# A change to a kernel

A Trainium2 kernel in Tile for eight cores. Each change is traced through the code before it is run; then its result is given, and at the end why.

## The inputs

From the reference program:

~~~python
D_MODEL = 1024
BATCH = 1
SEQ = 256
DEPTH = 2
GRID_W = 64
CTX_LEN = 256
D_MIX = D_MODEL
NA_HEADS = 8
NA_HEAD_DIM = 64
NA_WIDTH = NA_HEADS * NA_HEAD_DIM
NA_KR = 8
NA_KC = 16
DN_HEAD_DIM = 128
DN_WIDTH = D_MIX - NA_WIDTH
DN_HEADS = DN_WIDTH // DN_HEAD_DIM
DN_CONV = 5
DN_CHUNK = 64
ROPE_THETA = 10000.0
D_FF_DENSE = 2816
N_EXPERTS = 8
TOP_K = 2
D_FF_EXPERT = 3584
N_DENSE = (DEPTH + 1) // 2
N_MOE = DEPTH // 2
DEEPNORM_ALPHA = (2.0 * DEPTH) ** 0.25
DEEPNORM_BETA = (8.0 * DEPTH) ** -0.25
P_IN = 3 * NA_WIDTH + 4 * DN_WIDTH + 4 * DN_HEADS
LN_EPS = 1e-5
RMS_EPS = 1e-6
kernel_name = 'hybrid_natten_gdn_moe_diffusion_block'
_drawn_inputs = setup_float32
def setup_float32(seed: int = 0) -> dict:
    key = jax.random.key(0)
    ks = jax.random.split(key, 32)
    f32 = jnp.float32
    D = D_MODEL
    def nrm(k, shape, s):
        return jax.random.normal(k, shape, f32) * s
    dt = jnp.exp(jax.random.uniform(ks[9], (DEPTH, 2, DN_HEADS), f32, math.log(1e-3), math.log(1e-1)))
    return {
        'x': nrm(ks[0], (BATCH, SEQ, D), 1.0),
        'c': nrm(ks[1], (BATCH, D), 1.0),
        'ctx': nrm(ks[2], (BATCH, CTX_LEN, D), 1.0),
        'c_ctx': nrm(ks[3], (D,), 1.0),
        'w_mod': nrm(ks[4], (DEPTH, D, 6 * D), 0.5 * D ** -0.5),
        'b_mod': nrm(ks[5], (DEPTH, 6 * D), 0.02),
        'w_in': nrm(ks[6], (DEPTH, D, P_IN), D ** -0.5),
        'dn_conv_w': nrm(ks[7], (DEPTH, DN_CONV, 3 * DN_WIDTH), DN_CONV ** -0.5),
        'dn_a_log': jnp.log(jax.random.uniform(ks[8], (DEPTH, 2, DN_HEADS), f32, 1.0, 16.0)),
        'dn_dt_bias': dt + jnp.log(-jnp.expm1(-dt)),
        'dn_norm_g': 1.0 + nrm(ks[10], (DEPTH, DN_HEAD_DIM), 0.02),
        'na_rpb': nrm(ks[11], (DEPTH, NA_HEADS, 2 * NA_KR - 1, 2 * NA_KC - 1), 0.1),
        'na_out_g': 1.0 + nrm(ks[12], (DEPTH, NA_WIDTH), 0.02),
        'w_out': nrm(ks[13], (DEPTH, D_MIX, D), DEEPNORM_BETA * D_MIX ** -0.5),
        'ln1_g': 1.0 + nrm(ks[14], (DEPTH, D), 0.02),
        'ln1_b': nrm(ks[15], (DEPTH, D), 0.02),
        'ln2_g': 1.0 + nrm(ks[16], (DEPTH, D), 0.02),
        'ln2_b': nrm(ks[17], (DEPTH, D), 0.02),
        'ffn_w_gate': nrm(ks[18], (N_DENSE, D, D_FF_DENSE), D ** -0.5),
        'ffn_w_up': nrm(ks[19], (N_DENSE, D, D_FF_DENSE), D ** -0.5),
        'ffn_w_down': nrm(ks[20], (N_DENSE, D_FF_DENSE, D), DEEPNORM_BETA * D_FF_DENSE ** -0.5),
        'moe_router': nrm(ks[21], (N_MOE, D, N_EXPERTS), D ** -0.5),
        'moe_w_gate': nrm(ks[22], (N_MOE, N_EXPERTS, D, D_FF_EXPERT), D ** -0.5),
        'moe_w_up': nrm(ks[23], (N_MOE, N_EXPERTS, D, D_FF_EXPERT), D ** -0.5),
        'moe_w_down': nrm(ks[24], (N_MOE, N_EXPERTS, D_FF_EXPERT, D), DEEPNORM_BETA * D_FF_EXPERT ** -0.5),
    }
def setup_float32(seed=0):
    import zlib
    import numpy as np
    out = dict(_drawn_inputs(seed))
    spreads = {}
    factors = {'b_mod': 3.564, 'dn_a_log': 4.161, 'dn_norm_g': 44.786, 'na_rpb': 8.0, 'na_out_g': 26.511}
    for name, (base, spread) in spreads.items():
        noise = np.random.default_rng([zlib.crc32(name.encode()), seed]).standard_normal(out[name].shape)
        drawn = base * np.exp(spread * noise) if base else spread * noise
        out[name] = __import__('jax').numpy.asarray(drawn.astype(out[name].dtype))
    for name, factor in factors.items():
        out[name] = (out[name] * factor).astype(out[name].dtype)
    return out
def setup_inputs():
    return {k: jnp.asarray(v).astype(jnp.bfloat16) for k, v in setup_float32(0).items()}
~~~

## The kernel

This version passes the check below. Parts that the changes do not touch are left out, as marked.

~~~python
import math
from contextlib import ExitStack
import ml_dtypes
import numpy as np
import concourse.bass as bass
import concourse.tile as tile
from concourse import mybir
BF = mybir.dt.bfloat16
F32 = mybir.dt.float32
AF = mybir.ActivationFunctionType
OP = mybir.AluOpType
AX = mybir.AxisListType
RG = [list(range(8))]
C8 = ("core_a", "core_b", "hbm")
ALPHA = 4.0 ** 0.25
# ... lines 16 to 27 left out
def _consts():
    i = np.arange(128)
    ident = np.eye(128)
# ... lines 31 to 45 left out
    iota = np.tile(np.arange(256)[None, :], (128, 1))
    cb = np.concatenate([ident, ones, flip, mrev, low, iota], 1).astype(ml_dtypes.bfloat16)
# ... lines 48 to 75 left out
def _body(nc, tc, ins, outs, es):
# ... lines 77 to 79 left out
    V, S, G, T = nc.vector, nc.scalar, nc.gpsimd, nc.tensor
# ... lines 81 to 89 left out
    KB8 = 8192
    WB = 13 * KB8
    def M(name, shape, dt, off):
        return mm.tile(shape, dt, name=name, tag=name, offset=off)
# ... lines 94 to 96 left out
        def tile(self, shape, dt, name=None, tag=None):
            n = int(np.prod(shape[1:])) * (2 if dt == BF else 4)
            off = self.cur
            self.cur += (n + 31) // 32 * 32
            assert self.cur <= self.end, (name, self.cur, self.end)
            return M(name, shape, dt, off)
    NOSYNC = mybir.DependencyInfo(mybir.DependencyClass.NoSync, mybir.DependencyReason.DATA)
    def after(inst, *on):
        for o in on:
            tc.add_manual_dep(inst.ins, o.ins.name, NOSYNC, reason="order on the engine")
        return inst
    EXPLN, EXPTANH, SILU = "natural_log_exp_and_others", "exp_and_others", "silu_and_others"
    def actset(name, *on):
        return after(S.preload_act_table_set(name), *on)
    SYNC = mybir.DependencyInfo(mybir.DependencyClass.Sync, mybir.DependencyReason.DATA)
    def gate(inst, on):
        if on is not None:
            tc.add_manual_dep(inst.ins, on.ins.name, SYNC, reason="order of loads")
        return inst
    def ps(shape, dt=F32, tag="a", bufs=4):
        return pp.tile(shape, dt, name="ps" + tag, tag=tag, bufs=bufs)
    def pn(shape, dt=F32):
        return ps(shape, dt, "n", 2)
    def warm(rhs, n):
        p = ps([128, 512], F32, "n", 2)
        for _ in range(n):
            T.matmul(p[:], ident, rhs, start=True, stop=True)
    def pz_(shape, dt=F32):
        return ps(shape, dt, "b", 2)
    def xchg(out, in_, **pat):
        xchgs([out[:]], [(out[:], in_[:])], **pat)
# ... lines 128 to 138 left out
    cb = cp.tile([128, 1024], BF, name="cb")
# ... lines 140 to 142 left out
    ident = cb[:, 0:128]
    onesb = cb[:, 128:256]
# ... lines 145 to 147 left out
    low, iota = cb[:, 640:768], cb[:, 768:1024]
# ... lines 149 to 156 left out
    e6, e5, e46, one = (ct[:, k:k + 1] for k in range(4))
    actset(EXPTANH)
    wmA, wmB = [None, None], [None, None]
    def load_wmod(l, half, on=None):
# ... lines 161 to 191 left out
        xchg((modB if half else modA)[l], msnd[l, half], repeat="R p c -> S p R c")
# ... lines 193 to 196 left out
    xn_ = xar.tile([128, 4, 1024], BF, name="xnat")
    dma(out=xn_[:, 0:2, :], in_=ins["ctx"][0].rearrange("(t p) f -> p t f", p=128))
    xo_ = xar.tile([64, 1024], BF, name="xonat")
    def load_small_w(l, eng, on=None):
# ... lines 201 to 219 left out
    def load_in_w(l, w, soff, on=None, first=False):
# ... lines 221 to 242 left out
    def load_out_w(l, w, zoff, ooff, on=None):
# ... lines 244 to 257 left out
    vec = {}
    for nm in ("ln1_g", "ln1_b", "ln2_g", "ln2_b"):
        vec[nm] = cp.tile([128, 2, 8], BF, name="v" + nm)
    vec["dng"] = cp.tile([128, 2], BF, name="vdng")
    vec["nag"] = cp.tile([128, 2, 4], BF, name="vnag")
    dngf = cp.tile([128, 2], F32, name="dngf")
    rtr = cp.tile([128, 8, 8], BF, name="rtr")
# ... lines 265 to 284 left out
    def make_dg(l, w, on=None):
        wcf = cp.tile([128, 15], F32, name=f"wcf{l}")
        E = G if l else V
        i_ = E.tensor_copy(wcf[:], w["cv"][:].rearrange("p g j -> p (g j)"))
        if on is not None:
            after(i_, on)
        dg = M(f"dg{l}", [128, 15, 128], BF, WB + 74 * 1024)
        for q in range(15):
            E.tensor_scalar(dg[:, q, :], ident, wcf[:, q:q + 1], None, OP.mult)
        dgs.append(dg)
    def make_rp(w):
        G.tensor_tensor(w["rp"][:], w["rp"][:], mrev.unsqueeze(1).to_broadcast([128, 2, 256]), OP.add)
    ET_ = mybir.EngineType
    pe_order = lambda: tc.manual_schedule(engines={ET_.PE})
    es1 = ExitStack()
    es1.enter_context(pe_order())
    pxs = [ps([128, 2, 512], BF) for k2 in range(4)]
# ... lines 302 to 307 stand in the diff
    hT = M("hT0", [128, 8, 512], BF, 3 * KB8)
    for k in range(8):
        for v in range(2):
            src = pxs[k // 2][:, k % 2, v * 256:(v + 1) * 256]
            dst = hT[:, k, v * 256:(v + 1) * 256]
            if v or k % 4 == 3:
                hev = V.tensor_scalar(dst, src, sc1p[:, k, v:v + 1], mv(0, 0)[:, k, v:v + 1], OP.mult, OP.add)
            else:
                S.activation(dst, src, AF.Identity, scale=sc1p[:, k, v:v + 1], bias=mv(0, 0)[:, k, v:v + 1])
# ... lines 317 to 319 left out
    def b32(ap):
        return ap.unsqueeze(3).to_broadcast([128, 8, 2, 32])
# ... lines 322 to 337 left out
    def mixer(l, w, rhs_all, rhs_lat, lhs_tile, h_own, hook, tset, xres, extra):
        nW = 64 if l == 0 else 32
        early = Arena(WB, WB + 13 * 1024)
        pool = Arena(WB + 13 * 1024, WB + 74 * 1024)
        late = Arena(WB, WB + 13 * 1024)
        nd = lambda nm, shape, dt=BF: pool.tile(shape, dt, name=f"{nm}_{l}")
        ne = lambda nm, shape, dt=BF: early.tile(shape, dt, name=f"{nm}_{l}")
        nl = lambda nm, shape, dt=BF: late.tile(shape, dt, name=f"{nm}_{l}")
        two = lambda nm, shape, dt: [nd(nm + "a", shape, dt), nd(nm + "b", shape, dt)]
        gz = nd("gz", [128, 4, nW], F32)
# ... lines 348 to 351 left out
        dns = nd("dns", [128, 8, nW])
# ... lines 353 to 360 left out
        def proj(g):
# ... lines 362 to 364 left out
            for v in (1, 0):
                e_ = (V.tensor_copy if v else S.copy)(pad[:, g, v, 2:258], p[:, v * 256:(v + 1) * 256])
# ... lines 367 to 375 left out
        e_ = proj(2)
        bg = nd("bg", [128, 2, 2, 2], F32)
        ba5 = ba[:].rearrange("p (v c) w e -> p v c w e", v=2)
        for c in range(2):
            V.tensor_copy(bg[:, :, c, :].unsqueeze(2).unsqueeze(4),
                          ba5[:, :, bass.ds(d * (1 - 2 * c) + c, 1), :, bass.ds(d * 4 + h, 1)])
        bgf = bg[:].rearrange("p v c w -> p (v c) w")
        daf = nd("daf", [128, 2], F32)
        after(V.tensor_copy(daf[:], w["da"][:]), pe_)
        nea = nd("nea", [128, 1], F32)
        after(S.activation(nea[:], daf[:, 1:2], AF.Exp), tset)
        xg = nd("xg", [128, 4], F32)
        V.tensor_scalar(xg[:], bgf[:, :, 1], daf[:, 0:1], None, OP.add)
# ... lines 389 to 391 left out
        after(S.activation(ex[:], ex[:], AF.Exp, scale=-1.0), tset)
        lnx = nd("lnx", [128, 2, 4], F32)
        ln_ = after(S.activation(lnx[:], ex[:], AF.Ln, bias=one), tset)
        beta = nd("beta", [128, 4], F32)
        S.activation(beta[:], lnx[:, 0, :], AF.Exp, scale=-1.0)
        gg = nd("gg", [128, 4], F32)
# ... lines 398 to 405 stand in the diff
            pg = pz_([128, 2, 4])
            T.matmul(pg[:, 0, :], incl, gg[:], start=True, stop=True)
# ... lines 408 to 410 left out
            V.tensor_tensor(gc[:, 2, :], gc[:, 1, :], gc[:, 0, :], OP.subtract)
            egc = nd("egc", [128, 3, 4], F32)
            S.activation(egc[:], gc[:], AF.Exp)
            G_['gc'], G_['egc'] = gc, egc
            pr = G_['pr'] = pz_([128, 4, 128])
            for s in range(4):
                T.matmul(pr[:, s, :], gg[:, s:s + 1].to_broadcast([128, 128]), incl, start=True, stop=True)
# ... lines 418 to 423 stand in the diff
        rp2 = ne("rope2", [128, 2, 2, 128])
        for v in (1, 0):
            uf = us[v][:].rearrange("p s g c -> p (s g c)")
            for c in range(2):
                p = ps([128, 3, 128])
# ... lines 429 to 432 left out
                pf = p[:].rearrange("p g c -> p (g c)")
                th.append(after(S.activation(thts[c][:], pf, AF.Tanh, scale=0.5), t0))
                V.scalar_tensor_tensor(uf[:, bass.ds(c * 384 + d * (384 * (1 - 2 * c)), 384)], thts[c][:], 1.0, pf, OP.add, OP.mult)
# ... lines 436 to 444 stand in the diff
                S_ = cd[:, 512:1024].rearrange("p (s g w c) -> p s g w c", s=2, g=4, w=2)
                r2 = rp2[:].rearrange("p s g (b w c) -> p s (g b) w c", b=2, w=2)
                V.tensor_tensor(rp_[:], us[1][:, :, 0:2, :], C_, OP.mult)
                for w_ in range(2):
                    V.tensor_tensor(r2[:, :, :, w_, :], uu[:, :, :, 1 - w_, :], S_[:, :, :, w_, :], OP.mult)
                V.tensor_tensor(rp_[:], rp_[:], rp2[:], OP.add)
# ... lines 451 to 463 stand in the diff
            own_tokens()
        qT, kT = nd("qT", [64, 512]), nd("kT", [64, 512])
# ... lines 466 to 484 stand in the diff
        V.tensor_scalar(sc[:, 2, :], ss[:, :, 0], 128.0 ** -0.5, None, OP.mult)
        nat = nd("nat", [128, 4, 7, 128])
# ... lines 487 to 489 left out
        src_k = lambda s: us[0][:, s, 1, :] if s < 2 else rp_[:, s - 2, 1, :]
        src_q = lambda s: us[0][:, s, 0, :] if s < 2 else rp_[:, s - 2, 0, :]
        nq = lambda s: 2 if (l == 1 and s < 2) else 3
        def tr_(s):
            n = nq(s)
            V.tensor_scalar(nat[:, s, 0, :], src_k(s), sc[:, 0, s:s + 1], None, OP.mult)
            S.mul(nat[:, s, 1, :], src_k(s), sc[:, 1, s:s + 1])
            if n == 3:
                V.tensor_scalar(nat[:, s, 2, :], src_q(s), sc[:, 2, s:s + 1], None, OP.mult)
            p = ps([128, 3, 128], BF)
            for q in range(n):
                T.transpose(p[:, q, :], nat[:, s, q, :], ident)
# ... lines 502 to 515 left out
        def score(jn):
# ... lines 517 to 526 left out
            V.tensor_reduce(mx[:], p[:, 0:nk * 128], AX.X, OP.max, negate=True)
            S.activation(pb[:, 0:nk * 128], p[:, 0:nk * 128], AF.Exp, bias=mx[:], accum_out=rsum[:])
            V.reciprocal(rsum[:], rsum[:])
            V.tensor_scalar(pb[:, 0:nk * 128], pb[:, 0:nk * 128], rsum[:], None, OP.mult)
        def ptr(jn):
            v, qt = jobs[jn]
            nk, pb = (4 if v else 2), pbs[jn % 2]
            pt = pn([128, 4, 128], BF)
            for q in range(nk):
                T.transpose(pt[:, q, :], pb[:, q * 128:(q + 1) * 128], ident)
            dst = PTl if v == 1 else PTc
            (S.copy if qt else V.tensor_copy)(dst[:, 0:nk, qt * 128:(qt + 1) * 128], pt[:, 0:nk, :])
        def pvm(v):
            p = pn([128, 256])
            nk, dst = (4, PTl) if v == 1 else (2, PTc)
            for q in range(nk):
                T.matmul(p[:], vsb[:, q, :], dst[:, q, :], start=(q == 0), stop=(q == nk - 1))
# ... lines 544 to 549 stand in the diff
                    T.matmul(pz[:, m, :], w["z"][:, k, m * 128:(m + 1) * 128], h_own(k), start=(k == 0), stop=(k == 7))
            V.tensor_scalar(tz[:], pz[:], -44.0, None, OP.max)
            after(S.activation(tz[:], tz[:], AF.Exp, scale=-1.0), t6)
            after(S.activation(tz[:], tz[:], AF.Ln, bias=one), t6)
            S.activation(tz[:], tz[:], AF.Exp, scale=-1.0)
            V.scalar_tensor_tensor(gz[:], tz[:], dngf[:, l:l + 1], pz[:], OP.mult, OP.mult)
        def qgt():
# ... lines 557 to 559 left out
            for s in qs:
                V.tensor_scalar(nat[:, s, 3, :], src_q(s), sc[:, 3, s:s + 1], None, OP.mult)
                T.transpose(p[:, s, :], nat[:, s, 3, :], ident)
            S.copy(tk[:, qs[0]:4, 3, :], p[:, qs[0]:4, :])
# ... lines 564 to 569 left out
        def fill(n=1):
            for _ in range(n):
# ... lines 572 to 574 left out
            f_()
        zgate()
# ... lines 577 to 584 stand in the diff
        kk_(2)
        tr_(0)
        heat(1)
        kk_(3)
        tr_(1)
        heat(1)
        kk_(0)
        heat(1)
        kk_(1)
        heat(2)
# ... lines 595 to 619 left out
        def ev2(na, pa, nb, pb, add=None):
# ... lines 621 to 647 left out
        for q in range(3):
            X = evh("X", mm4((Nl[:, q], Tm[:])))
# ... lines 650 to 658 left out
        xchg(nar, nas, rearrange="R p S f -> S p R f")
        nwT = nd("nwT", [128, 4, 128])
        def wt():
            p = ps([128, 4, 128])
# ... lines 663 to 665 left out
            S.copy(nwT[:, 2:4, :], p[:, 2:4, :])
        Sf = Sb = None
        vns, Sbs, Sfs = two("vn", [128, 128], BF), two("Sb", [128, 128], BF), two("Sf", [128, 128], F32)
        def out_(s, vn, Sb):
            v, c = divmod(s, 2)
            if l == 0 or s >= 2:
                p3 = ps([128, 128])
                T.matmul(p3[:], vn[:], itr[:, s, :], start=True, stop=(s == 0))
                if s:
# ... lines 675 to 681 stand in the diff
            if s:
                T.matmul(p[:], nwT[:, s, :], Sb[:], start=False, stop=True)
# ... lines 684 to 688 left out
            if s < 3:
                p2 = ps([128, 128])
                T.matmul(p2[:], nat[:, s, 5, :], vn[:], start=True, stop=True)
                Sbn, Sfn = Sbs[s % 2], Sfs[s % 2]
                if s == 0:
                    V.tensor_copy(Sbn[:], p2[:])
                    S.copy(Sfn[:], p2[:])
                else:
                    V.scalar_tensor_tensor(Sbn[:], Sf[:], egc[:, 1, s:s + 1], p2[:], OP.mult, OP.add)
                    if s < 2:
                        V.scalar_tensor_tensor(Sfn[:], Sf[:], egc[:, 1, s:s + 1], p2[:], OP.mult, OP.add)
                Sf, Sb = Sfn, Sbn
# ... lines 701 to 707 stand in the diff
        rn = nl("rn", [128, nW], F32)
        after(S.activation(rn[:], pn_[:], AF.Ln, scale=1.0 / 512, bias=e6), t6)
        S.activation(rn[:], rn[:], AF.Exp, scale=-0.5)
        n2 = nl("n2", [128, 4, nW])
        nr2 = nar[:].rearrange("p (r e) f -> p r e f", e=2)
        V.tensor_tensor(n2[:], nr2[:, :, 0, :], nr2[:, :, 1, :], OP.add)
        nan = nl("nan", [128, 4, nW])
        t1 = nl("t1", [128, 4, nW], F32)
        V.tensor_tensor(t1[:], n2[:], vec["nag"][:, l, :].unsqueeze(2).to_broadcast([128, 4, nW]), OP.mult)
        V.tensor_tensor(nan[:], t1[:], rn[:].unsqueeze(1).to_broadcast([128, 4, nW]), OP.mult)
        xchg(dnr, dns, rearrange="R p S f -> S p R f")
        def wout(half, rhs):
            py = ps([128, 8, nW])
# ... lines 721 to 724 left out
            return py
        nv = nW // 32
# ... lines 727 to 737 stand in the diff
        late.mark = V.tensor_tensor(od[:], dr[:, :, 0, :], dr[:, :, 1, :], OP.add)
        sqd = nl("sqd", [128, 4, nW])
        S.activation(sqd[:], od[:], AF.Square)
        pd = pz_([128, 4, nW])
        T.matmul(pd[:], onesb, sqd[:], start=True, stop=True)
# ... lines 743 to 753 stand in the diff
    def resid_ln(l, nW, xres, py, gate, tset, pool, u="m0", fused=False):
        nv = nW // 32
        z = pool.tile([128, 8, nW], F32, name="z" + u)
        r4 = lambda a: a.rearrange("p k (v t) -> p k v t", v=nv)
        gb = gate.unsqueeze(3).to_broadcast([128, 8, nv, 32])
        V.tensor_tensor(r4(z[:]), r4(py[:]), gb, OP.mult)
        if fused:
            V.tensor_tensor(z[:], xres, z[:], OP.add)
        else:
            V.scalar_tensor_tensor(z[:], xres, ALPHA, z[:], OP.mult, OP.add)
        zs = pool.tile([128, 8, 2, nW], BF, name="zs" + u)
        V.tensor_copy(zs[:, :, 0, :], z[:])
        S.activation(zs[:, :, 1, :], z[:], AF.Square)
        p = ps([128, 2, nW])
        for k in range(8):
            T.matmul(p[:], onesb, zs[:, k, :, :], start=(k == 0), stop=(k == 7))
        st = pool.tile([128, 3, nW], F32, name="st" + u)
# ... lines 771 to 775 left out
        pool.last = S.activation(st[:, 1, :], st[:, 1, :], AF.Exp, scale=-0.5)
# ... lines 777 to 779 left out
    def affine(out, z, ca, cbias, nW, pool, nm):
        nv = nW // 32
        r4 = lambda a: a.rearrange("p k (v t) -> p k v t", v=nv)
# ... lines 783 to 788 left out
        V.tensor_tensor(r4(out[:]), r4(t[:]), cbias.unsqueeze(3).to_broadcast([128, 8, nv, 32]), OP.add)
    def coefs(lm, jsh, jsc, gname, bname, lv, pool, nm):
# ... lines 791 to 793 left out
        V.tensor_scalar(s1[:], mv(lm, jsc), 1.0, None, OP.add)
        gv = vec[gname][:, lv, :].unsqueeze(2).to_broadcast([128, 8, 2])
        bv = vec[bname][:, lv, :].unsqueeze(2).to_broadcast([128, 8, 2])
        V.tensor_tensor(a[:], s1[:], gv, OP.mult)
        V.tensor_tensor(b[:], s1[:], bv, OP.mult)
        V.tensor_tensor(b[:], b[:], mv(lm, jsh), OP.add)
        return a, b
    def vb(nm, l, nv):
        return vec[nm][:, l, :].unsqueeze(2).to_broadcast([128, 8, nv])
    def affine_x(out, z, l, pre, nW, pool, E=None):
        E = E or G
# ... lines 805 to 811 stand in the diff
        w1.update(load_small_w(1, nc.sync, e_))
    make_dg(0, w0, hev)
    make_rp(w0)
    extra = [lambda: (mod_mm(0, 1), mod_x(0, 1))]
    py, xa, late = mixer(0, w0, lambda k: hT[:, k, :], None, lambda k, ti: hT[:, k, ti * 128:(ti + 1) * 128],
                         lambda k: hown[:, k, :], hook0, t60, xoT[:], extra)
    load_in_w(1, w1, 2 * KB8, late.mark)
    mod_mm(1, 0)
    mod_mm(1, 1)
    z = resid_ln(0, 64, xa[:], py, mv(0, 2), late.t6, late, fused=True)
    xchgs([modA[1][:], modB[1][:]], [(modA[1][:], msnd[1, 0][:]), (modB[1][:], msnd[1, 1][:])], repeat="R p c -> S p R c")
    es1.close()
# ... lines 824 to 826 left out
    affine(h2, z, a1[:], b1[:], 64, late, "h2")
# ... lines 828 to 830 left out
    far = Arena(WB + 24 * 1024, WB + 58 * 1024)
    hg = far.tile([128, 8, 8, 64], BF, name="hg")
    xchg(hg, h2, repeat="R p k f -> S p R k f")
    warm(h2[:].rearrange("p k t -> p (k t)"), 9)
    make_dg(1, w1)
    make_rp(w1)
    t_ = actset(SILU, late.last)
    act = far.tile([128, 3, 512], BF, name="act")
    tfs = [far.tile([128, 512], F32, name=f"tf{q}") for q in range(2)]
    for f in range(3):
        n = 128 if f < 2 else 96
        pg = ps([128, 512]); pu = ps([128, 512])
# ... lines 843 to 847 left out
        sil = after(S.activation(tf[0:n, :], pg[0:n, :], AF.Silu), t_)
        V.tensor_tensor(act[0:n, f, :], tf[0:n, :], pu[0:n, :], OP.mult)
# ... lines 850 to 868 stand in the diff
    hown1 = cp.tile([128, 8, 64], BF, name="hown1")
    affine(hown1, z, a2[:], b2[:], 64, far, "hown1")
    x2 = cp.tile([128, 8, 64], F32, name="x2")
    affine_x(x2, z, 0, "ln2", 64, far)
    dump("x2", x2[:])
    mw = {}
    spots = [0, 1, 5, 6, 7, 8, 9, 10, 2, 3, 4] + [19, 20, 20.875, 21.75] + [11, 12]
    def mload(i, on=None):
        e, q = divmod(i, 3)
        off = int(spots[i % 17] * KB8)
        if q == 2:
            t = M(f"mw{i}", [128, 4, 1024], BF, off)
            G.memset(t[0:64, 3, :], 0.0)
            src = ins["moe_w_down"][0, e]
            gate(dma(out=t[:, 0:3, :], in_=src[0:384, :].rearrange("(k p) f -> p k f", p=128)), on)
            gate(dma(out=t[64:128, 3, :], in_=src[384:448, :]), on)
            mw[i] = t
            return
        else:
            t = M(f"mw{i}", [128, 8, 448], BF, off)
            src = ins["moe_w_up" if q else "moe_w_gate"][0, e].rearrange("(k p) f -> p k f", p=128)
        gate(dma(out=t[:], in_=src), on)
        mw[i] = t
    hT1 = M("hT1", [128, 8, 2, 8, 32], BF, 3 * KB8)
    ho4 = hown1[:].rearrange("p k (v t) -> p k v t", v=2)
    warm(hown1[:].rearrange("p k t -> p (k t)"), 8)
    xchgs([hT1[:]], [(hT1[:, :, v], ho4[:, :, v]) for v in range(2)], repeat="R p k f -> S p k R f")
    hT1f = hT1[:].rearrange("p k v r t -> p k (v r t)")
    def hook1(e_):
        for i in range(8):
            mload(i, e_)
    es1.enter_context(pe_order())
# ... lines 901 to 936 stand in the diff
        V.max_with_indices(m8[:, c, :], ix[:, c, :], lg[:, c, :])
    ixf = ep.tile([128, 2, 2], F32, name="ixf")
    V.tensor_copy(ixf[:], ix[:, :, 0:2])
    oh = ep.tile([128, 2, 2, 2, 8], BF, name="oh")
    i8 = iota8.unsqueeze(1).to_broadcast([128, 4, 8])
    xb = ixf[:].rearrange("p c j -> p (c j)").unsqueeze(2).to_broadcast([128, 4, 8])
    for q, op in enumerate((OP.is_equal, OP.is_gt)):
# ... lines 944 to 972 stand in the diff
    FW = 768
    rT = [T.shape_register(e) for e in range(8)]
    rS = [S.shape_register(e) for e in range(8)]
    rV = [V.shape_register(e) for e in range(8)]
    for e in range(8):
# ... lines 978 to 1021 stand in the diff
    for t in sls + uls + stg:
        G.memset(t[:], 0.0)
    FO = [0, 128, 256, 320]
# ... lines 1025 to 1031 stand in the diff
                for c in range(2):
                    T.matmul(p[:, j, :].shape_from_register(rT[e]), hn[:, c, 2 * k2 + j, :],
                             Pe[:, c, :].shape_from_register(rT[e]), start=(c == 0), stop=(c == 1))
            dst = hs[:, 2 * k2:2 * k2 + 2, :]
            if k2 % 2:
# ... lines 1037 to 1046 stand in the diff
                for j in range(2):
                    f = 2 * f2 + j
                    for k in range(8):
                        T.matmul(p[:, j, :].shape_from_register(rT[e]), w_[:, k, FO[f]:FO[f] + 128],
                                 hs[:, k, :].shape_from_register(rT[e]), start=(k == 0), stop=(k == 7))
            sl, ul = sls[f2], uls[f2]
# ... lines 1053 to 1060 stand in the diff
                for f in range(4):
                    T.matmul(p[:, j, :].shape_from_register(rT[e]), wd[:, f, (2 * m2 + j) * 128:(2 * m2 + j + 1) * 128],
                             mact[:, f, :].shape_from_register(rT[e]), start=(f == 0), stop=(f == 3))
            dst = st[:, 2 * m2:2 * m2 + 2, :]
            if m2 == 3:
                V.tensor_copy(dst.shape_from_register(rV[e]), p[:].shape_from_register(rV[e]))
            else:
                S.activation(dst.shape_from_register(rS[e]), p[:].shape_from_register(rS[e]), AF.Copy)
# ... lines 1069 to 1078 stand in the diff
    ysb = tp.tile([128, 512], BF, name="ysb")
    S.copy(ysb[:, 0:256], pf[:, 0:256])
    V.tensor_copy(ysb[:, 256:512], pf[:, 256:512])
    pt = ps([128, 4, 128], BF)
    for b_ in range(4):
        T.transpose(pt[:, b_, :], ysb[:, b_ * 128:(b_ + 1) * 128], ident)
    yn = tp.tile([128, 4, 128], BF, name="yn")
    V.tensor_tensor(yn[:], pt[:], gsl[:].unsqueeze(2).to_broadcast([128, 4, 128]), OP.mult)
    pf = ps([128, 256])
    for b_ in range(4):
        T.matmul(pf[:], yn[:, b_, :], PT[:, b_, :], start=(b_ == 0), stop=(b_ == 3))
    yo = tp.tile([128, 8, 32], F32, name="yo")
    V.tensor_copy(yo[:], pf[:].rearrange("p (s t) -> p s t", s=8))
    yr = cp.tile([128, 8, 32], F32, name="yr")
    xchg(yr, yo, rearrange="R p S f -> S p R f")
    ep = Arena(WB + 12 * 1024, WB + 6 * KB8)
    z = resid_ln(1, 32, x3[:], yr, mv(1, 5)[:, :, 1:2], t6, ep, "f1")
    xo = ep.tile([128, 8, 32], F32, name="xo")
    affine_x(xo, z, 1, "ln2", 32, ep, V)
    pt = [ps([32, 4, 128]) for _ in range(2)]
    for k in range(8):
        T.transpose(pt[k // 4][:, k % 4, :], xo[:, k, :], identf)
    on = ep.tile([32, 1024], BF, name="on")
    for q in range(2):
        (V.tensor_copy if q else S.copy)(on[:, q * 512:(q + 1) * 512], pt[q][:].rearrange("p a b -> p (a b)"))
    og = ep.tile([32, 8, 1024], BF, name="og")
    xchg(og, on, repeat="R p f -> S p R f")
    dma(out=outs[0][0].rearrange("(r p) f -> p r f", p=32), in_=og[:])
class _View:
    def __init__(self, ap):
        self.ap = ap
    def __getitem__(self, k):
        return self.ap
def fp_flat(t):
    return _View(t[:].rearrange("p s k t -> p s (k t)"))
def _re(pf, n):
    return _View(pf[:].rearrange("p (k t) -> p k t", t=n))
~~~

## The check

Each version is built for the chip and then run in the instruction-level simulator with its race detector on. The run must end, and the outputs must be finite and agree with the reference within bounds. A version can fail by a data race, a semaphore race, a deadlock, NaN or inf, wrong values, a read of memory that it has not written, or a refusal by the build. The simulator fills memory that was never written with NaN and refuses most reads of bytes that still belong to an earlier tile. Tile gives a tile its slot at its first write; tiles of one tag take their slots in the order in which the code first writes them, while other ready work may be reordered; a deadlock over slots is found when the kernel is built.

## Change 1, to the kernel above

~~~diff
--- before.py
+++ after.py
@@ -302,6 +302,7 @@
     for t in range(4):
         for k in range(8):
             T.transpose(pxs[k // 2][:, k % 2, t * 128:(t + 1) * 128], xn_[:, t, k * 128:(k + 1) * 128], ident)
+    warm(xn_[:, 0, 0:512], 4)
     sc1p = cp.tile([128, 8, 2], F32, name="sc1p")
     g0 = V.tensor_scalar(sc1p[:], mv(0, 1), 1.0, None, OP.add)
     load_later(g0)
@@ -398,8 +399,6 @@
         V.scalar_tensor_tensor(gg[:], xg[:], 0.0, lnx[:, 1, :], OP.max, OP.add)
         V.tensor_scalar(gg[:], gg[:], nea[:], -1.0, OP.mult, OP.mult)
         t0 = actset(EXPTANH, ln_)
-        if l == 0:
-            after(V.tensor_copy(dngf[:], vec["dng"][:]), ln_)
         hook(e_)
         G_ = {}
         def pgates():
@@ -418,6 +417,7 @@
         us = [nd("uc", [128, 2, 3, 128]), nd("ul", [128, 2, 3, 128])]
         thts = [ne(f"tht{q}", [128, 384], F32) for q in range(2)]
         jk = ne("jk", [128, 2, 128])
+        sqc = ne("sqc", [128, 2, 128], F32)
         ss = nd("ss", [128, 4, 2], F32)
         th = []
         rp_ = ne("rope", [128, 2, 2, 128])
@@ -436,9 +436,12 @@
             if v == 0:
                 t6 = actset(EXPLN, *th)
                 late.t6 = t6
-            for s in range(2):
+            if v == 0:
+                V.tensor_tensor(sqc[:], us[0][:, 1, 0:2, :], us[0][:, 1, 0:2, :], OP.mult)
+                V.tensor_reduce(ss[:, 1, :], sqc[:], AX.X, OP.add)
+            for s in range(1 + v):
                 for g in range(2):
-                    S.activation(jk[:, g, :], us[v][:, s, g, :], AF.Square, accum_out=ss[:, 2 * v + s, g:g + 1])
+                    jk_ = S.activation(jk[:, g, :], us[v][:, s, g, :], AF.Square, accum_out=ss[:, 2 * v + s, g:g + 1])
             if v:
                 uu = us[1][:, :, 0:2, :].rearrange("p s g (b w c) -> p s (g b) w c", b=2, w=2)
                 C_ = cd[:, 0:512].rearrange("p (s g c) -> p s g c", s=2, g=2)
@@ -451,13 +454,15 @@
                 pgates()
         V.tensor_copy(vsb[:, :, bass.ds(d * 64, 64)], pv[:, :, 0:64])
         gc, egc, pr = G_['gc'], G_['egc'], G_['pr']
+        after(S.activation(ss[:], ss[:], AF.Ln, bias=e46), t6)
+        ssx = S.activation(ss[:], ss[:], AF.Exp, scale=-0.5)
         late2 = Arena(pool.cur, pool.cur + 16 * 1024)
         Ee = nd("Ee", [128, 4, 128], F32)
         EI = nd("EI", [128, 4, 128], F32)
         E16T = nd("E16T", [128, 4, 128], F32)
         for s in range(4):
             S.activation(Ee[:, s, :], pr[:, s, :], AF.Abs, bias=gc[:, 0, s:s + 1], scale=-1.0)
-        after(S.activation(Ee[:], Ee[:], AF.Exp, scale=-1.0), t6)
+        after(S.activation(Ee[:], Ee[:], AF.Exp, scale=-1.0), t6, ssx)
         G.tensor_tensor(E16T[:], Ee[:], bc(m16T), OP.mult)
         G.tensor_tensor(EI[:], Ee[:], bc(incl), OP.mult)
         if l == 0:
@@ -466,19 +471,17 @@
         p = pn([64, 512])
         for k in range(8):
             T.matmul(p[:], w["qk"][:, k, 64:128], rhs_all(k), start=(k == 0), stop=(k == 7))
-        S.copy(kT[:], p[:])
+        V.tensor_copy(kT[:], p[:])
         if l == 0:
             p = pn([64, 512])
             for k in range(8):
                 T.matmul(p[:], w["qk"][:, k, 0:64], rhs_all(k), start=(k == 0), stop=(k == 7))
-            S.mul(qT[:], p[:], 0.125)
+            V.tensor_scalar(qT[:], p[:], 0.125, None, OP.mult)
         else:
             p = pn([64, 256])
             for k in range(8):
                 T.matmul(p[:], w["qk"][:, k, 0:64], rhs_lat(k), start=(k == 0), stop=(k == 7))
-            S.mul(qT[:, 256:512], p[:], 0.125)
-        after(S.activation(ss[:], ss[:], AF.Ln, bias=e46), t6)
-        S.activation(ss[:], ss[:], AF.Exp, scale=-0.5)
+            V.tensor_scalar(qT[:, 256:512], p[:], 0.125, None, OP.mult)
         sc = nd("sc", [128, 7, 4], F32)
         V.tensor_copy(sc[:, 0, :], ss[:, :, 1])
         V.scalar_tensor_tensor(sc[:, 1, :], ss[:, :, 1], -1.0, beta[:], OP.mult, OP.mult)
@@ -544,6 +547,8 @@
             vo = v * 32 if l == 0 else 0
             S.copy(nas[:, :, vo:vo + 32], p[:].rearrange("p (s t) -> p s t", s=8))
         def zgate():
+            if l == 0:
+                after(V.tensor_copy(dngf[:], vec["dng"][:]), *th)
             pz = pz_([128, 4, nW])
             for m in range(4):
                 for k in range(8):
@@ -577,8 +582,8 @@
         wp = pn([128, 512])
         def heat(n):
             for _ in range(n):
-                T.matmul(wp[:], ident, rhs_all(0), start=True, stop=True)
-        heat(5)
+                T.matmul(wp[:], ident, cb[:, 0:512], start=True, stop=True)
+        heat(4)
         tr_(2)
         tr_(3)
         heat(1)
@@ -675,7 +680,7 @@
                     T.matmul(p3[:], Sb[:], tk[:, s, 3, :], start=False, stop=True)
                 ce = d * (4 * (1 - 2 * c)) + 4 * c
                 vo = v * 32 if l == 0 else 0
-                S.copy(dns[:, bass.ds(ce, 4), vo:vo + 32], p3[:].rearrange("p (s t) -> p s t", s=4))
+                late.dl = S.copy(dns[:, bass.ds(ce, 4), vo:vo + 32], p3[:].rearrange("p (s t) -> p s t", s=4))
         for s in range(4):
             p = ps([128, 128])
             T.matmul(p[:], Tm[:, s, :], nat[:, s, 6, :], start=True, stop=(s == 0))
@@ -701,7 +706,6 @@
             out_(s, vn, Sb_old)
         sqn = nl("sqn", [128, 8, nW])
         S.activation(sqn[:], nar[:], AF.Square)
-        wp2 = pn([128, 512])
         pn_ = pz_([128, nW])
         for r in range(8):
             T.matmul(pn_[:], onesb, sqn[:, r, :], start=(r == 0), stop=(r == 7))
@@ -727,11 +731,6 @@
         r4 = lambda a: a.rearrange("p k (v t) -> p k v t", v=nv)
         g1 = mv(l, 2) if l == 0 else mv(l, 2)[:, :, 1:2]
         pyA = wout(0, nan)
-        for _ in range(10 if l == 0 else 14):
-            T.matmul(wp2[:], ident, rhs_all(0), start=True, stop=True)
-        xa = late2.tile([128, 8, nW], F32, name=f"xa_{l}")
-        V.tensor_tensor(r4(xa[:]), r4(pyA[:]), g1.unsqueeze(3).to_broadcast([128, 8, nv, 32]), OP.mult)
-        V.scalar_tensor_tensor(xa[:], xres, ALPHA, xa[:], OP.mult, OP.add)
         od = nl("od", [128, 4, nW], F32)
         odz = nl("odz", [128, 4, nW], F32)
         dr = dnr[:].rearrange("p (r e) f -> p r e f", e=2)
@@ -743,11 +742,16 @@
         rd = nl("rd", [128, 4, nW], F32)
         after(S.activation(rd[:], pd[:], AF.Ln, scale=1.0 / 128, bias=e6), t6)
         S.activation(rd[:], rd[:], AF.Exp, scale=-0.5)
+        wp = pn([128, 512])
+        heat(2)
         dnn = nl("dnn", [128, 4, nW])
-        V.tensor_tensor(odz[:], od[:], gz[:], OP.mult)
+        oz_ = V.tensor_tensor(odz[:], od[:], gz[:], OP.mult)
+        xa = late2.tile([128, 8, nW], F32, name=f"xa_{l}")
+        after(V.tensor_tensor(r4(xa[:]), r4(pyA[:]), g1.unsqueeze(3).to_broadcast([128, 8, nv, 32]), OP.mult), oz_)
+        V.scalar_tensor_tensor(xa[:], xres, ALPHA, xa[:], OP.mult, OP.add)
         V.tensor_tensor(dnn[:], odz[:], rd[:], OP.mult)
         py = wout(1, dnn)
-        late2.mark, late2.t6 = late.mark, late.t6
+        late2.mark, late2.t6, late2.dl = late.mark, late.t6, late.dl
         return py, xa, late2
     def bw(ap, nW):
         return ap.unsqueeze(1).to_broadcast([128, 8, nW])
@@ -805,7 +809,7 @@
         nv = nW // 32
         t = pool.tile([128, 8, nW], F32, name=f"afx{l}{pre}")
         E.tensor_tensor(t[:], z[:], vec[pre + "_g"][:, l, :].unsqueeze(2).to_broadcast([128, 8, nW]), OP.mult)
-        E.tensor_tensor(out[:], t[:], vec[pre + "_b"][:, l, :].unsqueeze(2).to_broadcast([128, 8, nW]), OP.add)
+        return E.tensor_tensor(out[:], t[:], vec[pre + "_b"][:, l, :].unsqueeze(2).to_broadcast([128, 8, nW]), OP.add)
     def hook0(e_):
         load_wmod(1, 0, e_)
         load_wmod(1, 1, e_)
@@ -850,19 +854,21 @@
         if f == 0:
             load_out_w(1, w1, 4 * KB8, 11 * KB8, sil)
     t6 = actset(EXPLN, sil)
-    fp = far.tile([128, 8, 8, 64], BF, name="fp")
+    fps = [far.tile([128, 8, 4, 64], BF, name=f"fp{q}") for q in range(2)]
+    frs = [far.tile([128, 8, 256], BF, name=f"fr{q}") for q in range(2)]
     for m in range(8):
         p = ps([128, 512])
         for f in range(3):
             n = 128 if f < 2 else 96
             T.matmul(p[:], fw["down"][0:n, f, m * 128:(m + 1) * 128], act[0:n, f, :], start=(f == 0), stop=(f == 2))
-        (V.tensor_copy if m % 2 else S.copy)(fp[:, :, m, :], p[:].rearrange("p (s t) -> p s t", s=8))
-    fr = far.tile([128, 8, 512], BF, name="fr")
-    xchg(fr, fp_flat(fp), rearrange="R p S f -> S p R f")
-    warm(fp[:, 7].rearrange("p k t -> p (k t)"), 9)
+        (V.tensor_copy if m % 2 else S.copy)(fps[m // 4][:, :, m % 4, :], p[:].rearrange("p (s t) -> p s t", s=8))
+        if m % 4 == 3:
+            xchg(frs[m // 4], fp_flat(fps[m // 4]), rearrange="R p S f -> S p R f")
+    warm(cb[:, 0:512], 7)
     pf = ps([128, 512])
-    for r in range(8):
-        T.matmul(pf[:], ident, fr[:, r, :], start=(r == 0), stop=(r == 7))
+    for q in range(2):
+        for r in range(8):
+            T.matmul(pf[:, 256 * q:256 * q + 256], ident, frs[q][:, r, :], start=(r == 0), stop=(r == 7))
     far = Arena(WB, WB + 17 * 1024)
     z = resid_ln(0, 64, x1[:], _re(pf, 64), mv(0, 5), t6, far, "f0")
     a2, b2 = coefs(1, 0, 1, "ln2_g", "ln2_b", 0, ca, "cB")
@@ -901,36 +907,39 @@
     py, xa, late = mixer(1, w1, lambda k: hT1f[:, k, :], lambda k: hT1f[:, k, 256:512],
                      lambda k, ti: hT1f[:, k, ti * 128:(ti + 1) * 128], lambda k: hown1[:, k, 32:64], hook1, far.last,
                          x2[:, :, 32:64], [])
-    for i in range(8, 11):
-        mload(i)
-    for i in range(11, 14):
-        mload(i, late.mark)
+    mload(8)
+    mload(10)
+    for i in (9, 11, 12):
+        mload(i, late.dl)
     z = resid_ln(1, 32, xa[:], py, mv(1, 2)[:, :, 1:2], late.t6, late, "m1", fused=True)
     es1.close()
     a1, b1 = coefs(1, 3, 4, "ln1_g", "ln1_b", 1, ca, "cC")
     h2b = cp.tile([128, 8, 32], BF, name="h2b")
     affine(h2b, z, a1[:, :, 1:2], b1[:, :, 1:2], 32, late, "h2b")
     x3 = cp.tile([128, 8, 32], F32, name="x3")
-    affine_x(x3, z, 1, "ln1", 32, late)
+    ax_ = affine_x(x3, z, 1, "ln1", 32, late)
     dump("x3", x3[:])
+    for i in range(13, 17):
+        mload(i, ax_)
     ep = Arena(WB, WB + 6 * KB8)
     hg2 = ep.tile([128, 8, 8, 32], BF, name="hg2")
-    xchg(hg2, h2b, repeat="R p k f -> S p k R f")
+    xchg(hg2, h2b, repeat="R p k f -> S p R k f" if False else "R p k f -> S p k R f")
     hg2f = hg2[:].rearrange("p k r t -> p k (r t)")
+    tS = actset(SILU, late.last)
+    es1.enter_context(pe_order())
+    warm(cb[:, 0:512], 8)
+    pl = ps([128, 2, 8])
+    for c in range(2):
+        for k in range(8):
+            T.matmul(pl[:, c, :], hg2f[:, k, c * 128:(c + 1) * 128], rtr[:, k, :], start=(k == 0), stop=(k == 7))
+    lg = ep.tile([128, 2, 8], F32, name="lg")
+    V.tensor_copy(lg[:], pl[:])
     hn = ep.tile([128, 2, 8, 128], BF, name="hn")
     for c in range(2):
         p = ps([128, 8, 128], BF)
         for k in range(8):
             T.transpose(p[:, k, :], hg2f[:, k, c * 128:(c + 1) * 128], ident)
-        (S.copy if c else V.tensor_copy)(hn[:, c], p[:])
-    pl = ps([128, 2, 8])
-    for c in range(2):
-        for k in range(8):
-            T.matmul(pl[:, c, :], hg2f[:, k, c * 128:(c + 1) * 128], rtr[:, k, :], start=(k == 0), stop=(k == 7))
-    lg = ep.tile([128, 2, 8], F32, name="lg")
-    e_ = V.tensor_copy(lg[:], pl[:])
-    for i in range(14, 17):
-        mload(i, e_)
+        S.copy(hn[:, c], p[:])
     m8 = ep.tile([128, 2, 8], F32, name="m8")
     ix = ep.tile([128, 2, 8], mybir.dt.uint32, name="ix")
     for c in range(2):
@@ -944,29 +953,24 @@
         V.tensor_tensor(oh[:, q].rearrange("p c j e -> p (c j) e"), i8, xb, op)
     sl_ = ep.tile([128, 2, 2, 8], BF, name="sel")
     V.tensor_tensor(sl_[:], oh[:, :, :, 0, :], oh[:, :, :, 1, :], OP.add)
-    sf = ep.tile([128, 2, 8], F32, name="sf")
-    V.tensor_copy(sf[:], sl_[:, 0])
     pq = ps([128, 6, 8])
     def acc(out, terms):
         for n_, (a_, b_) in enumerate(terms):
             T.matmul(out, a_, b_, start=(n_ == 0), stop=(n_ == len(terms) - 1))
     s0_, s1_, c0_, c1_ = (sl_[:, q, c, :] for q in range(2) for c in range(2))
     acc(pq[:, 2, :], [(onesb, s0_), (onesb, s1_)])
+    acc(pq[:, 3, :], [(onesb, c0_), (onesb, c1_)])
     acc(pq[:, 4, :], [(low, s0_)])
     acc(pq[:, 5, :], [(low, s1_), (onesb, s0_)])
-    acc(pq[:, 3, :], [(onesb, c0_), (onesb, c1_)])
     acc(pq[:, 0, :], [(low, s0_), (onesb, c0_), (onesb, c1_)])
     acc(pq[:, 1, :], [(low, s1_), (onesb, s0_), (onesb, c0_), (onesb, c1_)])
     cnt = ep.tile([128, 2, 8], mybir.dt.int32, name="cnt")
     V.tensor_scalar(cnt[:, 0, :], pq[:, 2, :], 1.0, None, OP.max)
+    sf = ep.tile([128, 2, 8], F32, name="sf")
+    V.tensor_copy(sf[:], sl_[:, 0])
     posl = ep.tile([128, 2, 8], F32, name="posl")
-    V.tensor_copy(posl[:], pq[:, 4:6, :])
+    cl_ = V.tensor_copy(posl[:], pq[:, 4:6, :])
     V.tensor_copy(cnt[:, 1, :], pq[:, 3, :])
-    so = ep.tile([128, 2, 2, 8], F32, name="so")
-    V.tensor_tensor(so[:], pq[:, 0:2, :].unsqueeze(2).to_broadcast([128, 2, 2, 8]), oh[:, 0], OP.mult)
-    slot = ep.tile([128, 2, 2, 2], F32, name="slot")
-    V.tensor_reduce(slot[:, 0], so[:], AX.X, OP.add)
-    V.tensor_scalar(slot[:, 1], slot[:, 0], -256.0, None, OP.add)
     _, wreg = nc.values_load_multi_w_load_instructions(cnt[0:1, 0, :], engines=[ET_.PE, ET_.Activation, ET_.DVE],
                                                        min_val=1, max_val=256)
     _, oreg = nc.values_load_multi_w_load_instructions(cnt[0:1, 1, :], engines=[ET_.Pool], min_val=0, max_val=512)
@@ -978,44 +982,50 @@
         T.move_shape([rT[e]], [[(1, wreg[e])]])
         for E_, r_ in ((S, rS), (V, rV)):
             E_.move_shape([r_[e]], [[(1, wreg[e]), (256, 2)]])
-    pj_off = ep.cur
+    so = ep.tile([128, 2, 2, 8], F32, name="so")
+    slot = ep.tile([128, 2, 2, 2], F32, name="slot")
+    so_ = after(V.tensor_tensor(so[:], pq[:, 0:2, :].unsqueeze(2).to_broadcast([128, 2, 2, 8]), oh[:, 0], OP.mult), cl_)
     Pj = ep.tile([128, 2, 2, 512], BF, name="Pj")
-    for c in range(2):
-        for j in range(2):
-            for hf in range(2):
-                V.tensor_scalar(Pj[:, j, c, hf * 256:(hf + 1) * 256], iota, slot[:, hf, c, j:j + 1], None, OP.is_equal)
-    Pm = ep.tile([128, 2, 512], BF, name="Pm")
-    for c in range(2):
-        V.tensor_tensor(Pm[:, c], Pj[:, 0, c], Pj[:, 1, c], OP.add)
+    Pm = M("Pm", [128, 2, 512], BF, int(22.75 * KB8))
+    PT = ep.tile([128, 4, 256], BF, name="PT")
+    gsl = ep.tile([128, 4], F32, name="gsl")
     df = ep.tile([128, 2, 2], F32, name="df")
-    V.tensor_tensor(df[:, :, 1], m8[:, :, 1], m8[:, :, 0], OP.subtract)
-    tS = actset(SILU, after(S.activation(df[:, :, 1], df[:, :, 1], AF.Exp), late.last))
-    V.tensor_scalar(df[:, :, 0], df[:, :, 1], 1.0, None, OP.add)
-    V.reciprocal(df[:, :, 0], df[:, :, 0])
-    V.tensor_tensor(df[:, :, 1], df[:, :, 1], df[:, :, 0], OP.mult)
     gh = ep.tile([128, 2, 2, 2], BF, name="gh")
-    V.tensor_copy(gh[:, :, :, 0], df[:])
-    V.tensor_tensor(gh[:, :, :, 1], df[:], gh[:, :, :, 0], OP.subtract)
-    pg_ = ps([128, 4, 2])
-    for b_ in range(4):
-        n_ = 0
+    def combine(on):
+        V.tensor_reduce(slot[:, 0], so[:], AX.X, OP.add)
+        V.tensor_scalar(slot[:, 1], slot[:, 0], -256.0, None, OP.add)
         for c in range(2):
             for j in range(2):
-                T.matmul(pg_[:, b_, :], Pj[:, j, c, b_ * 128:(b_ + 1) * 128], gh[:, c, j, :], start=(n_ == 0), stop=(n_ == 3))
-                n_ += 1
-    gsl = ep.tile([128, 4], F32, name="gsl")
-    V.tensor_reduce(gsl[:], pg_[:], AX.X, OP.add)
-    ppt = ps([128, 4, 2, 128], BF)
-    for b_ in range(4):
+                for hf in range(2):
+                    after(V.tensor_scalar(Pj[:, j, c, hf * 256:(hf + 1) * 256], iota, slot[:, hf, c, j:j + 1], None,
+                                          OP.is_equal), on)
         for c in range(2):
-            T.transpose(ppt[:, b_, c, :], Pm[:, c, b_ * 128:(b_ + 1) * 128], ident)
-    PT = ep.tile([128, 4, 256], BF, name="PT")
-    S.copy(PT[:], ppt[:].rearrange("p b c t -> p b (c t)"))
+            after(V.tensor_tensor(Pm[:, c], Pj[:, 0, c], Pj[:, 1, c], OP.add), on)
+        V.tensor_tensor(df[:, :, 0], m8[:, :, 0], m8[:, :, 1], OP.subtract)
+        after(S.activation(df[:, :, 0], df[:, :, 0], AF.Tanh, scale=0.5), tS)
+        V.tensor_scalar(df[:, :, 1], df[:, :, 0], -0.5, 0.5, OP.mult, OP.add)
+        V.tensor_scalar(df[:, :, 0], df[:, :, 0], 0.5, 0.5, OP.mult, OP.add)
+        V.tensor_copy(gh[:, :, :, 0], df[:])
+        V.tensor_tensor(gh[:, :, :, 1], df[:], gh[:, :, :, 0], OP.subtract)
+    def combine_mm():
+        pg_ = ps([128, 4, 2])
+        for b_ in range(4):
+            n_ = 0
+            for c in range(2):
+                for j in range(2):
+                    T.matmul(pg_[:, b_, :], Pj[:, j, c, b_ * 128:(b_ + 1) * 128], gh[:, c, j, :], start=(n_ == 0), stop=(n_ == 3))
+                    n_ += 1
+        V.tensor_reduce(gsl[:], pg_[:], AX.X, OP.add)
+        ppt = ps([128, 4, 2, 128], BF)
+        for b_ in range(4):
+            for c in range(2):
+                T.transpose(ppt[:, b_, c, :], Pm[:, c, b_ * 128:(b_ + 1) * 128], ident)
+        S.copy(PT[:], ppt[:].rearrange("p b c t -> p b (c t)"))
     tp = Arena(WB, WB + 4 * 1024)
     macts = [ep.tile([128, 4, 256], BF, name=f"mact{i}") for i in range(2)]
     hss = [ep.tile([128, 8, 256], BF, name=f"hs{i}") for i in range(2)]
-    Pes = [ep.tile([128, 2, 256], BF, name=f"Pe{i}") for i in range(2)]
-    stg = [M("stg0", [128, 8, 256], BF, pj_off), ep.tile([128, 8, 256], BF, name="stg1")]
+    Pes = [M(f"Pe{i}", [128, 2, 256], BF, (11 + i) * KB8 + 7168) for i in range(2)]
+    stg = [ep.tile([128, 8, 256], BF, name=f"stg{i}") for i in range(2)]
     fpx = ep.tile([128, 8, FW], BF, name="fpx")
     sls = [tp.tile([128, 2, 256], BF, name=f"sl{i}") for i in range(2)]
     uls = [tp.tile([128, 2, 256], BF, name=f"ul{i}") for i in range(2)]
@@ -1025,7 +1035,7 @@
     def dispatch(e):
         Pe, hs = Pes[e % 2], hss[e % 2]
         for c in range(2):
-            V.tensor_scalar(Pe[:, c, :], iota, posl[:, c, e:e + 1], sf[:, c, e:e + 1], OP.is_equal, OP.mult)
+            i_ = V.tensor_scalar(Pe[:, c, :], iota, posl[:, c, e:e + 1], sf[:, c, e:e + 1], OP.is_equal, OP.mult)
         for k2 in range(4):
             p = pn([128, 2, 256])
             for j in range(2):
@@ -1037,10 +1047,9 @@
                 V.tensor_copy(dst.shape_from_register(rV[e]), p[:].shape_from_register(rV[e]))
             else:
                 S.activation(dst.shape_from_register(rS[e]), p[:].shape_from_register(rS[e]), AF.Copy)
-    dispatch(0)
-    for e in range(8):
-        wg, wu, wd, mact = mw[3 * e], mw[3 * e + 1], mw[3 * e + 2], macts[e % 2]
-        hs, st = hss[e % 2], stg[e % 2]
+        return i_
+    def gate_up(e):
+        wg, wu, mact, hs = mw[3 * e], mw[3 * e + 1], macts[e % 2], hss[e % 2]
         for f2 in range(2):
             pg = ps([128, 2, 256]); pu = ps([128, 2, 256])
             for w_, p in ((wg, pg), (wu, pu)):
@@ -1053,8 +1062,9 @@
             sil = after(S.activation(sl[:].shape_from_register(rS[e]), pg[:].shape_from_register(rS[e]), AF.Silu), tS)
             V.tensor_copy(ul[:].shape_from_register(rV[e]), pu[:].shape_from_register(rV[e]))
             V.tensor_tensor(mact[:, 2 * f2:2 * f2 + 2, :], sl[:], ul[:], OP.mult)
-        if e < 7:
-            dispatch(e + 1)
+        return sil
+    def down(e):
+        wd, mact, st = mw[3 * e + 2], macts[e % 2], stg[e % 2]
         for m2 in range(4):
             p = pz_([128, 2, 256])
             for j in range(2):
@@ -1069,10 +1079,24 @@
         G.tensor_copy(fpx[:, :, bass.ds(oreg[e], 256)], st[:])
         for i in range(17 + 3 * e, min(20 + 3 * e, 24)):
             mload(i)
+    dispatch(0)
+    on_ = dispatch(1)
+    for e in range(8):
+        sil = gate_up(e)
+        if e:
+            down(e - 1)
+        if e == 2:
+            combine(on_)
+        if e == 4:
+            combine_mm()
+        if e + 2 < 8:
+            on_ = dispatch(e + 2)
+    down(7)
     t6 = actset(EXPLN, sil)
     tp = Arena(WB, WB + 12 * 1024)
     fr1 = tp.tile([128, 8, 512], BF, name="fr1")
     xchg(fr1, _View(fpx[:, :, 0:512]), rearrange="R p S f -> S p R f")
+    warm(cb[:, 0:512], 10)
     pf = ps([128, 512])
     for r in range(8):
         T.matmul(pf[:], ident, fr1[:, r, :], start=(r == 0), stop=(r == 7))
~~~

### Trace

1. The hunks in order.
- Four `warm` matmuls on `xn_` (tag n).
- The `dngf` copy moves into `zgate`.
- New `sqc` (1024 B) in the early arena; row 1 of `ss` moves to VectorE.
- Ln/Exp of `ss` move before `Ee`.
- The `kT`/`qT` evacuations move to VectorE.
- `heat` reads `cb`; `wp2` goes and a second `wp` comes.
- `late.dl` is recorded; `xa` is formed later.
- `affine_x` returns its last add.
- `fp`/`fr` are each split in two.
- Expert loads are regated.
- Routing is reordered under PE program order.
- Gates come from Tanh; `combine`/`combine_mm` are deferred.
- `Pm`, `Pe*` and `stg0` move.
- The expert loop becomes skewed.

2. First hunk. Does `warm(xn_[:, 0, 0:512], 4)` read unwritten bytes? Tile 0 of `xn_` comes from `dma(out=xn_[:, 0:2, :], ...)`, and the transposes read it just before. Its 512 fp32 columns fill one tag n bank, and nothing reads the result. Closed.

3. `dngf`. The only printed reader is the last line of `zgate`; the copy is now the first statement of `zgate` for l=0. `th` is filled in the v loop before `zgate()` is called. Layer 1 reads column 1, which the same whole-tile copy wrote. Closed.

4. `ss`. The loop runs v=1 then v=0. At v=1, `range(2)` fills rows 2 and 3 on ScalarE. At v=0, `range(1)` fills row 0, and VectorE writes row 1 from `us[0][:, 1, 0:2, :]`. `sqc` is [128,2,128] fp32 and the reduce along X gives [128,2], matching `ss[:, 1, :]`. Both c writes to `us[0]` precede it. All four rows exist before the moved Ln, which keeps bias `e46`. `sc` reads `ss` afterwards. Visible early tiles are 3072+512+1024+1024+1024 = 6656 of 13312; the rest is not printed, so the total cannot be formed.

5. `kT`, `qT`. VectorE may read PSUM and write bf16 into SBUF; the Trainium skill's narrow-write rule concerns writes into PSUM only. For l=1 only columns 256:512 are written, as before. Legal.

6. `heat` and `wp`. Does rebinding `wp` strand the old bank? `heat` reads `wp` at call time, so earlier heats go to the old tile and `heat(2)` to the new one. No heat returns to the old tile, so its slot frees. PE order is pd, heat, `wout(1)`. No printed line still names `wp2`. `pyA` stays live until `xa`, and with `py` that is two of four tag a slots. The `after(..., oz_)` joins two VectorE instructions in code order, so no cycle arises.

7. `late.dl`. In layer 1, `out_` sets it when s=2 and again at s=3, and it is copied to `late2.dl` before the return. Loads 9, 11 and 12 sit at spots 3, 19 and 20. Spot 3 holds `hT1`, which `heat` no longer reads late. Could the earlier gate overwrite live mixer data? The tiles overlap by offset, and Tile tracks their accessors, so the release still holds each load; the gate is additional. `late2` starts at the same `pool.cur`, since no `nd` tile was added before it, so loads 11 and 12 meet the same later tiles as in the base version.

8. FFN exchange. `fps` are 2×4096 B and `frs` 2×4096 B, the same 16384 B as `fp` plus `fr`. m=0..3 go to half 0 and m=4..7 to half 1; `fp_flat` gives [128,8,256]. Column 256q + (m%4)*64 + t equals m*64 + t, which `_re(pf, 64)` expects. Does the second group's start spoil the first? The skill's PSUM page states that `first_mm` clears bits, not data; group 0 has finished its sum in code order. Values stand.

9. Loads 13..16 are gated on `ax_`, a real instruction now that `affine_x` returns it. Spots: 13 at 20.875 to 21.75, 14 at 21.75 to 22.75, 15 at 11, 16 at 12 (units of 8192 B). They replace the mixer's `pool` tiles, `dg1` and out-weight bytes, whose last readers precede them in code.

10. `ep` bytes: hg2 4096, lg 64, hn 4096 (8256); m8, ix, ixf, oh, sel, cnt, sf, posl add 544 (8800); so and slot 160 (8960); Pj 4096 (13056); PT 2048 (15104); gsl, df, gh 96 (15200); macts 4096 (19296); hss 8192 (27488); stg 8192 (35680); fpx 12288 (47968). The limit is 49152. It fits with 1184 B left.

11. Moved tiles. `Pe0` covers 97280..98304 and mw15 covers 90112..97280: adjacent. `Pe1` ends at 106496, which is WB. `Pm` covers 186368..188416; mw14 ends at 186368 and `dg1` at 186112. The size of the `mm` pool is left out. At the end, `fr1`, `ysb`, `yn`, `yo` reach 11264, over hg2, hn and Pj, all dead; PT and gsl lie from 13056 on, beyond 12288. Does the second `ep` at 12288 hit PT? Its first write depends on `yr`, after the PT matmuls.

12. Expert loop. Before the loop: dispatch 0 and 1. e=0: gate_up 0, dispatch 2 into hs[0], already read. e=1: gate_up 1, down 0, dispatch 3. e=4: gate_up 4 writes mact[0], last read by down 2 at e=3; then down 3 reads mact[1]. e=7: gate_up 7, down 6, then down 7. The copies into `fpx` stay in ascending e on Pool, which the overlapping 256-column windows require. The loads in down(0) are 17, 18, 19 at spots 0, 1, 5, used by expert 0 only; down(1) gives 20..22 at spots 6..8 (expert 1); down(2) gives 23 at spot 9 (mw6, read by gate_up 2). mw17 is first needed in down(5). No wait cycle.

13. Deferred combine. At e=2, `on_` is the VectorE write of dispatch 3, so `Pj` follows it on the same engine. `so` was computed before the loop, freeing `pq`. `combine_mm` at e=4 reads Pj, gh and Pm after their writes; ppt is 2048 B, one bank. The tail reads gsl and PT later. Gates: 0.5+0.5·tanh((m0−m1)/2) equals the two-way softmax, and its complement is in column 1. Whether the Silu set holds Tanh is not stated, but the skill's ScalarE page says the back end loads a table before each activation needing one.

14. `es1.enter_context(pe_order())` has no printed close after it. Does that hang PE? The remaining PE code is consistent in program order. Tags a, b and n are first written in that order. What the builder does with an open context is not shown, so no failure follows.

15. `pq` groups are issued 2, 3, 4, 5, 0, 1, each finished before the next starts. `sf`, `posl` and `cnt` keep their sources, and `cl_` precedes `so` on VectorE.

16. Weighing: no certain fault was found. The riskiest new accesses are the moved `Pe` tiles, closed by mw15/mw16 being 7168 B each, and the reuse of `hs` by `dispatch(e + 2)`, closed by `gate_up(e)` standing before it. Residual risks are the unseen `mm` size and the open context. The forecast is a pass.

Verdict before the run: it passes the check (chance of passing: 77 in 100).

### Result

The version was refused by the build.

~~~text
AssertionError: In a pool, same tags must have the same bufs, align_bytes and offset, but bufs 1 != 1 or align_bytes 32 != 32 or offset 106496 != 158720 for fr1
~~~

## Trying a fix

The message refuses two tiles of tag `fr1` in one pool: `bufs` 1 and `align_bytes` 32 agree, the offsets do not. `M` uses the name as the tag. 106496 is 13 * 8192 = `WB`, where the tail's `tp` arena puts its first tile, `fr1`. 158720 is `WB` + 51 * 1024: the first `far` starts at 24 KiB, then `hg` takes 8 KiB, `act` 3, the two `tf` 4, the two `fps` 8 and `fr0` 4, so the tile named by `f"fr{q}"` for q = 1 starts at 51 KiB. Change 1 set this off by splitting `fr` into a numbered pair. With both placements kept in the one pool, the repair must supply distinct tags. Renaming the pair leaves both placements and the tail alone. The other new or moved printed names, `fp0`, `sqc`, `Pe0`, `stg0` and their partners among them, repeat no printed tag at another offset.

~~~diff
--- before.py
+++ after.py
@@ -856,5 +856,5 @@
     t6 = actset(EXPLN, sil)
     fps = [far.tile([128, 8, 4, 64], BF, name=f"fp{q}") for q in range(2)]
-    frs = [far.tile([128, 8, 256], BF, name=f"fr{q}") for q in range(2)]
+    frs = [far.tile([128, 8, 256], BF, name=f"frh{q}") for q in range(2)]
     for m in range(8):
         p = ps([128, 512])
~~~

The pair becomes `frh0` and `frh1`, so `fr1` names only the tail tile at 106496. Offsets, sizes and the arena total stay the same, and no access changes. A left-out line could already use the new names, which is unlikely. The refusal came before scheduling and simulation, so a later fault may be hidden: the PE order context without a printed close, the tighter tile reuse or the Tanh gates. A pass remains likelier. Chance of passing: 76 in 100.

The patched version was refused by the build.

~~~text
AssertionError: manual_schedule region(s) left open at end of walk: [2336]
~~~

### A second try, on top of the first

The first try's cause is confirmed: the `fr1` refusal is gone and a fault that it hid now shows. One `manual_schedule` region, [2336], is still open when the builder's walk ends. `pe_order()` makes such regions and `es1` holds them. The printed entries and closes pair up twice: the entry before `pxs` with the close after the first exchange of `modA[1]`, and the entry after `hook1` with the close after the `m1` call of `resid_ln`. Change 1 adds a third, `es1.enter_context(pe_order())` after `tS`, with no close. Step 14 named the missing close but took no failure from it. This repair supplies the end, inside `_body`. Right after `down(7)` the region still covers routing and the whole skewed expert loop, and the tail runs outside it, as in the kernel above.

~~~diff
--- before.py
+++ after.py
@@ -1093,4 +1093,5 @@
             on_ = dispatch(e + 2)
     down(7)
+    es1.close()
     t6 = actset(EXPLN, sil)
     tp = Arena(WB, WB + 12 * 1024)
~~~

All three printed entries now have a close, so no region should stay open. The order of the routing sums, dispatches, `gate_up`, `down` and `combine_mm` on PE is kept. No space or tag count changes. The tail's matmuls may be reordered, but their data and slot dependencies stay, as before the change. The simulator has not yet run, so a fault in the moved tiles, the `dngf` or `ss` moves, or the Tanh gates could still show. A pass is likelier. Chance of passing: 77 in 100.

The patched version passed the check.

The run confirms both repairs: the renamed pair removes the tag clash, and the added `es1.close()` ends the open region. The patch cures both faults for the check; no chip ran it. Routing and the expert loop keep their PE order. Given up is only that order over the tail, including `warm(cb[:, 0:512], 10)`. Another place for the close is after the last `dma`.

## Why change 1 failed

`def M(name, shape, dt, off)` allocates with `tag=name, offset=off`, and `Arena.tile` passes its `name` straight through. A name is therefore a tag bound to one offset, and a pool refuses a second offset for it. Before the change the FFN tile was named plain `fr`, so the tail's name was unique.

The second refusal has a rule of its own: a `manual_schedule` region that is entered must also be closed before the builder's walk ends. In the kernel above both printed entries through `es1` were followed by `es1.close()`.

On a chip. The build refuses this version, so no program exists and nothing reaches a chip.

The trace in hindsight. Step 8 checked the sizes, columns and PSUM groups of `fps` and `frs` but never expanded `name=f"fr{q}"` into `fr0` and `fr1`. It treated a tile's name as a mere label. Step 11 then mentioned the other `fr1` by that very name while adding up `tp`, and did not compare the two. The printed `M`, set beside `fr1 = tp.tile(..., name="fr1")`, showed two offsets under one tag before any run.

Step 16's "no certain fault was found" is therefore false. Of its residual risks, the open context was a real fault, hidden behind the first refusal; the size of `mm` was not one.

Step 14 noticed that the `es1.enter_context(pe_order())` which change 1 adds after the second mixer had no printed close. Its conclusion, "so no failure follows", was wrong: with the tiles renamed, the build refused the open region, and the patched version with the close passed. The byte sums in steps 8, 10 and 11, and the sum of the visible tiles in step 4, recount correctly.

To carry over. When a change splits or renames tiles whose names are also pool tags with fixed offsets, expand every formatted name and search the whole kernel for the same name at another offset. When it enters a scheduling context, find the line that closes it.
